# A change to a kernel

A Trainium2 kernel in raw Bass. Each change is traced through the code before it is run; then its result is given, and at the end why.

## The inputs

From the reference program:

~~~python
D_MODEL = 2048
BATCH = 1
SEQ = 256
DEPTH = 1
CHUNK = 64
D_MIX = D_MODEL
D_LRU = D_MIX // 2
N_LRU_HEADS = 8
LRU_HEAD_DIM = D_LRU // N_LRU_HEADS
D_SC = D_MIX - D_LRU
N_SC_GROUPS = 16
SC_GROUP_DIM = D_SC // N_SC_GROUPS
LRU_CONV_W = 4
SC_CONV_W = 3
RG_C = 8.0
D_FF = 5632
EPS = 1e-6
D_IN = 2 * D_LRU + 3 * D_SC
kernel_name = "hybrid_rglru_shortconv_macaron_block"
_drawn_inputs = setup_inputs
def setup_inputs(seed: int = 0) -> dict:
    key = jax.random.key(seed)
    ks = jax.random.split(key, 32)
    f32 = jnp.float32
    def nrm(k, shape, fan_in):
        return jax.random.normal(k, shape, f32) * (fan_in ** -0.5)
    def gain(k, shape):
        return 1.0 + 0.05 * jax.random.normal(k, shape, f32)
    L = DEPTH
    u = jax.random.uniform(ks[20], (L, D_LRU), f32, 0.9, 0.999)
    a0 = u ** (1.0 / RG_C)
    lam = jnp.log(a0) - jnp.log1p(-a0)
    return {
        "x": jax.random.normal(ks[0], (BATCH, SEQ, D_MODEL), f32),
        "ffn1_pre_g": gain(ks[1], (L, D_MODEL)),
        "ffn1_w_gate": nrm(ks[2], (L, D_MODEL, D_FF), D_MODEL),
        "ffn1_w_up": nrm(ks[3], (L, D_MODEL, D_FF), D_MODEL),
        "ffn1_w_down": nrm(ks[4], (L, D_FF, D_MODEL), D_FF),
        "ffn1_post_g": gain(ks[5], (L, D_MODEL)),
        "mix_pre_g": gain(ks[6], (L, D_MODEL)),
        "w_in": nrm(ks[7], (L, D_MODEL, D_IN), D_MODEL),
        "lru_conv_w": nrm(ks[8], (L, LRU_CONV_W, D_LRU), LRU_CONV_W),
        "lru_conv_b": 0.01 * jax.random.normal(ks[9], (L, D_LRU), f32),
        "lru_w_r": nrm(ks[10], (L, N_LRU_HEADS, LRU_HEAD_DIM, LRU_HEAD_DIM), LRU_HEAD_DIM),
        "lru_b_r": 0.01 * jax.random.normal(ks[11], (L, N_LRU_HEADS, LRU_HEAD_DIM), f32),
        "lru_w_i": nrm(ks[12], (L, N_LRU_HEADS, LRU_HEAD_DIM, LRU_HEAD_DIM), LRU_HEAD_DIM),
        "lru_b_i": 0.01 * jax.random.normal(ks[13], (L, N_LRU_HEADS, LRU_HEAD_DIM), f32),
        "lru_lambda": lam,
        "sc_conv_w": nrm(ks[14], (L, SC_CONV_W, D_SC), SC_CONV_W),
        "w_out": nrm(ks[15], (L, D_MIX, D_MODEL), D_MIX),
        "mix_post_g": gain(ks[16], (L, D_MODEL)),
        "ffn2_pre_g": gain(ks[17], (L, D_MODEL)),
        "ffn2_w_gate": nrm(ks[18], (L, D_MODEL, D_FF), D_MODEL),
        "ffn2_w_up": nrm(ks[19], (L, D_MODEL, D_FF), D_MODEL),
        "ffn2_w_down": nrm(ks[21], (L, D_FF, D_MODEL), D_FF),
        "ffn2_post_g": gain(ks[22], (L, D_MODEL)),
    }
def setup_inputs(seed=0):
    import zlib
    import numpy as np
    out = dict(_drawn_inputs(seed))
    spreads = {}
    factors = {'lru_conv_b': 3.309, 'lru_b_r': 64.0, 'lru_b_i': 52.549, 'ffn2_post_g': 3.577}
    for name, (base, spread) in spreads.items():
        noise = np.random.default_rng([zlib.crc32(name.encode()), seed]).standard_normal(out[name].shape)
        drawn = base * np.exp(spread * noise) if base else spread * noise
        out[name] = __import__('jax').numpy.asarray(drawn.astype(out[name].dtype))
    for name, factor in factors.items():
        out[name] = (out[name] * factor).astype(out[name].dtype)
    return out
~~~

## The kernel

This version passes the check below. Parts that the changes do not touch are left out, as marked.

~~~python
import concourse.bass as bass
from concourse import mybir
from contextlib import ExitStack
P = 128
TOK = 2
W = 512
GK = 2
SLOTS = 4
EPS = 1e-6
def hybrid_block_kernel(nc, x, f1_pre, f1_wg, f1_wu, f1_wd, f1_post, mix_pre, w_in, conv_w, conv_b,
                        w_r, b_r, w_i, b_i, lam, sc_w, w_out, mix_post, f2_pre, f2_wg, f2_wu, f2_wd,
                        f2_post, out):
# ... lines 13 to 15 left out
    D, F = f1_wg.shape[1], f1_wg.shape[2]
    DIN = w_in.shape[2]
    DL = lam.shape[1]
    HEADS = w_r.shape[1]
    TAPS_A, TAPS_B = conv_w.shape[1], sc_w.shape[1]
    T = TOK * P
    KD, KF = D // P, F // P
    MC = W // P
    NC = D // W
    FC = F // W
    JC = DL // W
    GP, GF = KD // GK, KF // GK
    assert x.shape == (1, T, D) and DIN == 5 * DL and 2 * DL == D and JC == 2 and HEADS == DL // P
    assert GP == 2 * SLOTS and GF == 22 and NC == 4
# ... lines 30 to 38 stand in the diff
    before, uses, last_use, count = [], [], [None] * SLOTS, [0] * SLOTS
    for g, s in enumerate(slots):
        before.append(last_use[s])
        count[s] += 1
        uses.append(count[s])
        last_use[s] = g
    class Place:
        def __init__(self, g0, it=0, stride=0):
            self.g0, self.it, self.stride = g0, it, stride
        def slot(self, j):
            return slots[self.g0 + j]
        def count(self, j):
            return self.it * self.stride + (self.g0 + j + 1)
        def first(self, j):
            return before[self.g0 + j] is None
        def freed(self, j):
            return self.it * self.stride + (before[self.g0 + j] + 1)
        def loaded(self, j):
            g = self.g0 + j
            per = 16 * (uses[g + self.stride] - uses[g]) if self.stride else 0
            return self.it * per + 16 * uses[g]
    PAIRS = (FC - 1) // 2
    HALVES = 2 * PAIRS
    UNITS = HALVES * GP
    SEVEN = (0, 2, 4, 6)
    NS = len(SEVEN)
    B21, B22, B11, B12 = range(4)
    U2, V4, V3 = range(3)
# ... lines 67 to 75 left out
    FORMS = [slice(FORM[p, name], FORM_END, 6) for p, name in ((0, "D1"), (1, "D1"), (1, "D2"), (0, "S1"), (0, "S2"), (0, "S4"))]
    FORMS.insert(1, slice(FORM[0, "D2"], n_forms))
    NF = len(FORMS)
# ... lines 79 to 84 stand in the diff
    def rows(w):
        return w[0].rearrange("(k p) n -> p k n", p=P)
    ffn_w = {0: (rows(f1_wg), rows(f1_wu), rows(f1_wd)), 1: (rows(f2_wg), rows(f2_wu), rows(f2_wd))}
    w_in_v, w_out_v = rows(w_in), rows(w_out)
    x_v, out_v = rows(x), rows(out)
    keep = nc.dram_tensor("resid_keep", [P, TOK, D], f32, kind="Internal").ap()
    ctx = ExitStack()
    with ctx:
        def sb(name, shape, dt=f32):
            return ctx.enter_context(nc.sbuf_tensor(name, shape, dt))
        def sem(name):
            return ctx.enter_context(nc.semaphore(name))
        ring_at = (nc.sbuf_base + 31) // 32 * 32
        raw = sb("raw", [P, SLOTS, GK, W])
# ... lines 99 to 102 left out
        resid = sb("resid", [P, TOK, D])
        gpost = sb("gpost", [P, D])
        act_g = sb("act_g", [P, TOK, W])
        hid = sb("hid", [P, TOK, W])
        hid_x = sb("hid_x", [P, TOK, W])
# ... lines 108 to 121 left out
        first = (nc.sbuf_base + 31) // 32 * 32
        region_at = first + (ring_at - first) % line
        region_size = 4 * 2 * KF * T
        sb("region", [P, (region_at - first + region_size) // 4])
        def at(name, shape, offset, dt=f32):
            size = 4
            for n in shape[1:]:
# ... lines 129 to 136 stand in the diff
        x32, _ = at("x32", [P, KD, T], o)
        tsum, _ = at("tsum", [P, 2, 3, W], o)
        t_lo, o = at("t_lo", [P, 2, 3, W], o, f32r)
        act_x, o = at("act_x", [P, TOK, W], o)
        assert o <= 4 * KF * T
        def over(name, shape, dt, place):
            return nc.alloc_sbuf_tensor_at(name, shape, dt, offset=place)
        ring = 4 * SLOTS * GK * W
        resid_at = ring_at + 3 * ring + 2 * 4 * KD * T
        u_raw = [over(f"u_raw{n}", [P, 2, 4, W], f32, a) for n, a in enumerate((ring_at, resid_at))]
# ... lines 147 to 152 stand in the diff
            return (act_g, act_x) if q[1] % 2 == 0 else (hid, hid_x)
        def product(q, b):
            return half(q)[b // 2][:, b % 2]
        o = 4 * KD * T
# ... lines 157 to 174 left out
        def bank(n, width=W, start=0):
            if isinstance(n, int):
                return ps[:, n * W + start:n * W + start + width]
            return ps[:, ds(n * W + start, width)]
        def columns(n, width=W):
            return slice(n * width, n * width + width) if isinstance(n, int) else ds(n * width, width)
        def part(t):
            return slice(t * P, t * P + P)
        raw_full = [sem(f"raw_full{s}") for s in range(SLOTS)]
        hi_ready = sem("hi_ready")
        lo_ready = sem("lo_ready")
        w_used = sem("w_used")
        tok0_done = sem("tok0_done")
# ... lines 188 to 190 left out
        heads_in, gpost_in = sem("heads_in"), sem("gpost_in")
# ... lines 192 to 196 left out
        fg_done = sem("fg_done")
# ... lines 198 to 240 left out
        hT_out = sem("hT_out")
# ... lines 242 to 249 stand in the diff
            return lin(q, NS, NS * HALVES * f + n + 1 - (f + 1))
# ... lines 251 to 265 left out
        HI_FIRST = ("split:0 hi:0 split:1 hi:1 split:2 split:3 hi:2 hi:3 split:4 hi:4 split:5 hi:5 "
                    "split:6 split:7 hi:6 hi:7")
        LO_FIRST = HI_FIRST.replace("hi", "lo")
        HI = ("square:0 split:0 hi:0 split:1 split:2 square:1 hi:1 split:3 hi:2 hi:3 split:4 hi:4 "
              "split:5 hi:5 split:6 split:7 hi:6 hi:7")
# ... lines 271 to 276 stand in the diff
        PHASE = ("up1", "in", "up2")
        Z = [(kind, jc) for kinds in (("gate", "lru"), ("c", "x", "b")) for jc in range(JC) for kind in kinds]
        Z_COL = {kind: n * DL for n, kind in enumerate(("lru", "gate", "b", "c", "x"))}
# ... lines 280 to 288 left out
        def _(sync):
            def load(pl, j, src):
                s = pl.slot(j)
# ... lines 292 to 299 stand in the diff
                    sync.dma_start(small_b[row:row + n, :], a).then_inc(small_b_in, 16)
                    row += n
# ... lines 302 to 307 left out
            def load_chunk(pl, w, c, js):
                for j in js:
                    load(pl, j, w[:, GK * j:GK * j + GK, columns(c)])
            def ffn(f):
                up, down = starts[f"up{f + 1}"], starts[f"down{f + 1}"]
                w_gate, w_up, w_down = ffn_w[f]
                for j in range(GP):
                    load_chunk(Place(up), w_gate, 0, [j])
                    for k in (X_LOADS[j] if f == 0 else ()):
                        t, c = BLOCKS[k]
                        sync.dma_start(resid[:, t, columns(c)], x_v[:, t, columns(c)]).then_inc(x_in[k], 16)
                if f == 0:
                    load_small_b()
                for j in range(GP):
                    load_chunk(Place(up + GP), w_up, 0, [j])
                    if f == 1 and j == 3:
                        sync.wait_ge(resid_new, 2 * NBLK)
                        sync.dma_start(keep, resid[:]).then_inc(resid_kept, 16)
# ... lines 326 to 330 left out
                for j in range(GF):
# ... lines 332 to 334 left out
                        sync.wait_ge(unit_used, unit_count(f, (0, HALVES - 1), 5))
                    load_chunk(Place(down), w_down, 0, [j])
# ... lines 337 to 346 stand in the diff
                    if q[1] == 0 and p < 4:
                        old = Place(starts[f"up{f + 1}"])
                        if p < 2:
                            sync.wait_ge(lo_ready, old.count(2 * GP - 3 + 2 * p))
# ... lines 351 to 354 left out
                    first = W + 2 * W * (c // 2)
# ... lines 356 to 359 left out
                    if seven(q, p):
# ... lines 361 to 365 left out
                        sync.dma_start(raw_u[:, B12], w[:, GK * p + 1, cols(1, 1)]).then_inc(pair_raw[n % 2], 16)
                    if q[1] or p >= 4:
                        sync.wait_ge(unit_used, unit_count(f, q, p - 4))
                    if seven(q, p):
                        sync.dma_start(raw_u[:, B21:B22 + 1].rearrange("p n c -> p (n c)"),
                                       w[:, GK * p, cols(0, 2)]).then_inc(unit_raw[p % 4], 16)
# ... lines 372 to 395 left out
        def _(pool):
# ... lines 397 to 424 left out
                def form(name, p):
                    return xf32[:, FORM[p, name]:FORM_END:6, 1]
                def tile(p, k, t):
                    return x32[:, 2 * p + k:KD:4, part(t)]
                base = NF * f
                pool.tensor_tensor(form("D1", 0), tile(0, 1, 0), tile(0, 1, 1), ALU.subtract).then_inc(form_sum, 1)
                pool.tensor_tensor(xf32[:, FORM[0, "D2"], 1], x32[:, 0, part(0)], x32[:, 0, part(1)], ALU.subtract
                                   ).then_inc(form_sum, 1)
                pool.tensor_tensor(form("D1", 1), tile(1, 1, 0), tile(1, 1, 1), ALU.subtract).then_inc(form_sum, 1)
                pool.tensor_tensor(form("D2", 1), tile(1, 0, 0), tile(1, 0, 1), ALU.subtract).then_inc(form_sum, 1)
                pool.tensor_tensor(form("S1", 0), tile(0, 1, 1), tile(0, 0, 1), ALU.add).then_inc(form_sum, 1)
                pool.wait_ge(form_sum, base + 5)
                pool.tensor_tensor(form("S2", 0), form("S1", 0), tile(0, 1, 0), ALU.subtract).then_inc(form_sum, 1)
                pool.wait_ge(form_sum, base + 6)
                pool.tensor_tensor(form("S4", 0), tile(0, 0, 0), form("S2", 0), ALU.subtract).then_inc(form_sum, 1)
            def pair_sums(f):
                for q in range(HALVES):
                    for n, p in enumerate(SEVEN):
                        if not seven((0, q), p):
                            continue
                        first = W + 2 * W * (q // 2)
                        pool.wait_ge(pair_raw[n % 2], pair_count(f, (0, q), n))
                        pool.dma_start(unit(u_raw, p)[:, B12], ffn_w[f][q % 2][:, GK * p + 1, first:first + W],
                                       accum_op=ALU.add).then_inc(pair_sum[n % 2], 16)
# ... lines 449 to 452 left out
            pool.wait_ge(w_used, starts["in"])
# ... lines 454 to 463 left out
        def _(act):
            sc = nc.scalar
            act.dma_start(small_a[:], f1_pre[0].rearrange("(k p) -> k p", p=P)).then_inc(small_a_in, 16)
            act.wait_ge(pool_set, 1)
            sc.activation(act_g[:, 0, 0:1], power[:, 0:1], ACT.Copy).then_inc(table_in, 1)
            act.wait_ge(table_in, 1)
            def split(pl, j):
                s = pl.slot(j)
                act.wait_ge(raw_full[s], pl.loaded(j))
# ... lines 473 to 487 stand in the diff
                act.wait_ge(blk_xp, NBLK * r + k + 1)
                for m in range(MC):
                    f = MC * c + m
                    ins = sc.activation(xT_hi[:, f, part(t)], bank(2 * c + t, P, m * P), ACT.Copy,
                                        scale=cst[:, r * KD + f:r * KD + f + 1])
                ins.then_inc(blk_hi, 1)
# ... lines 494 to 612 left out
            def summed_chunks(g0, n_groups, hook):
                with act.Fori(0, NC - 1) as it:
                    pl = Place(g0 + n_groups, it, n_groups)
                    for j in range(n_groups):
                        if j == hook:
                            act.wait_ge(w_used, pl.count(-1))
                            for t in range(TOK):
                                bank_square(it, t)
                        split(pl, j)
            def ffn(f):
                up, down = starts[f"up{f + 1}"], starts[f"down{f + 1}"]
# ... lines 624 to 630 left out
                for j in range(GF):
# ... lines 632 to 636 left out
                        for n in range(2 * TOK):
                            pair_copy(f, (0, HALVES), n, M5 + n)
# ... lines 639 to 645 stand in the diff
                    act.wait_ge(z_xp, q)
                else:
# ... lines 648 to 651 left out
            def z_take(q):
# ... lines 653 to 656 left out
                for h in range(2):
                    src = bank(XP + h).rearrange("p (m q) -> p m q", q=T)
                    dst = slice(2 * h, 2 * h + 2)
                    if kind == "gate":
                        sc.activation(gl[jc][:, dst], src, ACT.Gelu_apprx_tanh).then_inc(z_taken, 1)
                    elif kind == "lru":
                        sc.copy(xpad[:, dst, pad:], src).then_inc(z_taken, 1)
                    else:
                        sc.copy(cc[:, dst], src).then_inc(z_taken, 1)
# ... lines 666 to 720 left out
        def _(dve):
            ve = nc.vector
            steps = [0]
            def chain(ins):
                steps[0] += 1
                ins.then_inc(step, 1)
                dve.wait_ge(step, steps[0])
            def split(pl, j):
                s = pl.slot(j)
                dve.wait_ge(hi_ready, pl.count(j))
                ve.tensor_tensor(w_lo[:, s], raw[:, s], w_hi[:, s].bitcast(f32), ALU.subtract
# ... lines 732 to 740 stand in the diff
                ve.reduce_sum(tot[:, 0, t:t + 1], sums[:, 0, t], axis=AX.X).then_inc(tot_post, 1)
                dve.wait_ge(tot_post, TOK * d + t + 1)
                ve.tensor_scalar(mean[:, 0, t:t + 1], tot[:, 0, t:t + 1], k / D, k * EPS, ALU.mult, ALU.add
                                 ).then_inc(mean_post, 1)
# ... lines 745 to 753 stand in the diff
                t, c = BLOCKS[k]
                dve.wait_ge(blk_hi, NBLK * r + k + 1)
                for m in range(MC):
                    f = MC * c + m
                    ins = ve.scalar_tensor_tensor(out=xT_lo[:, f, part(t)], in0=bank(2 * c + t, P, m * P),
                                                  scalar=cst[:, r * KD + f:r * KD + f + 1],
                                                  in1=xT_hi[:, f, part(t)].bitcast(f32),
                                                  op0=ALU.mult, op1=ALU.subtract)
# ... lines 762 to 768 stand in the diff
                        split(pl, n)
                    elif what == "lo":
# ... lines 771 to 776 stand in the diff
                        update(r - 1, n, *BLOCKS[n])
            def pre_norm(r):
# ... lines 779 to 781 left out
                ve.tensor_scalar(mean[:, 1, :], tot[:, 1, :], 1 / D, EPS, ALU.mult, ALU.add).then_inc(mean_pre, 1)
            def hidden(f):
                dve.wait_ge(w_used, starts[f"up{f + 1}"] + 2 * GP)
                dve.wait_ge(silu_done, TOK * (f + 1))
                for t in range(TOK):
                    ve.scalar_tensor_tensor(out=hid[:, t], in0=bank(2 + t), scalar=rstd[:, 1, t:t + 1],
                                            in1=act_g[:, t], op0=ALU.mult, op1=ALU.mult).then_inc(hid_done, 1)
            def pair_hidden(f, q, t):
                dve.wait_ge(act_ready, lin(q, 1, TOK * PAIRS * f + t))
                dve.wait_ge(evac, lin(q, EVAC, EVAC * (HALVES * f + 1)))
                ve.scalar_tensor_tensor(out=half(q)[t][:], in0=half(q)[t][:], scalar=rstd[:, 1, t:t + 1],
                                        in1=half((0, 0))[t][:], op0=ALU.mult, op1=ALU.mult).then_inc(pair_hid, 1)
# ... lines 794 to 896 left out
            def summed_chunks(d, g0, n_groups, hook):
                with dve.Fori(0, NC - 1) as it:
                    for j in range(n_groups):
                        if j == hook:
                            for t in range(TOK):
                                gain_bank(d, it, t)
                        split(Place(g0 + n_groups, it, n_groups), j)
            def ffn(f):
                up, down = starts[f"up{f + 1}"], starts[f"down{f + 1}"]
# ... lines 906 to 919 left out
                for j in range(GF):
# ... lines 921 to 925 left out
                        pair_hidden(f, last, 0)
                        pair_hidden(f, last, 1)
# ... lines 928 to 934 stand in the diff
                    dve.wait_ge(small_xp, 2)
                    ve.tensor_copy(cst[:, KD:], bank(7, NB)).then_inc(cst_ready, 1)
# ... lines 937 to 956 left out
            def conv(dst, m, first_col, taps, weights, bias, done=None):
                for k in range(taps):
                    src = xpad[:, m, first_col + k:first_col + k + T]
                    wk = cst[:, weights + HEADS * k:weights + HEADS * k + 1]
                    if k == 0 and bias is not None:
                        ins = ve.tensor_scalar(dst[:, m], src, wk, bias, ALU.mult, ALU.add)
                    elif k == 0:
                        ins = ve.tensor_scalar(dst[:, m], src, wk, None, ALU.mult)
# ... lines 965 to 1025 left out
            def mixer_steps(q, j):
# ... lines 1027 to 1036 left out
                if (q, j) in Y_PART:
                    n = Y_PART[q, j]
                    dve.wait_ge(y_hi, n + 1)
                    ve.tensor_tensor(hT_lo[:, MC * n:MC * n + MC, :], yy[:],
                                     hT_hi[:, MC * n:MC * n + MC, :].bitcast(f32), ALU.subtract).then_inc(y_lo, 1)
# ... lines 1042 to 1046 left out
            for q in range(1, NZ):
                for j in range(GP):
                    mixer_steps(q, j)
                    split(Place(starts["in"] + GP * q), j)
            for j in range(GP):
                mixer_steps(NZ, j)
# ... lines 1053 to 1063 stand in the diff
            def products(pl, j, hi, lo, kt, t, dst, start, stop):
                s = pl.slot(j)
                for k in range(GK):
                    xh, xl = hi[:, kt + k, part(t)], lo[:, kt + k, part(t)]
                    te.matmul(dst, xh, w_hi[:, s, k], start=start and k == 0, stop=False)
                    te.matmul(dst, xh, w_lo[:, s, k], start=False, stop=False)
                    last = te.matmul(dst, xl, w_hi[:, s, k], start=False, stop=stop and k == GK - 1)
                return last
            def group(pl, j, hi, lo, jk, n_groups, banks):
                pe.wait_ge(lo_ready, pl.count(j))
                for t in range(TOK):
                    last = products(pl, j, hi, lo, GK * jk, t, banks[t], jk == 0, jk == n_groups - 1)
                last.then_inc(w_used, 1)
            def last_groups(pl, j0, hi, lo, n_groups, banks, at_group=None, r=None):
                for t in range(TOK):
                    for j in range(j0, n_groups):
                        if r and t == 1 and j == j0 + 2:
                            block_transpose(r, 0)
                        if t == 0:
                            if at_group:
                                at_group(j)
                            pe.wait_ge(lo_ready, pl.count(j))
# ... lines 1086 to 1090 left out
            def block_transpose(r, k):
                t, c = BLOCKS[k]
                if r:
                    pe.wait_ge(resid_new, NBLK * (r - 1) + k + 1)
                else:
                    pe.wait_ge(x_in[k], 16)
                for m in range(MC):
                    last = te.transpose(bank(2 * c + t, P, m * P), resid[:, t, c * W + m * P:c * W + m * P + P],
                                        ident[:])
                last.then_inc(blk_xp, 1)
# ... lines 1101 to 1124 left out
            def summed_chunks(g0, n_groups, r):
                def chunk(pl, n, r=None):
                    banks = (bank(n * 2), bank(n * 2 + 1))
                    for j in range(n_groups - 4):
                        group(pl, j, hT_hi, hT_lo, j, n_groups, banks)
                    last_groups(pl, n_groups - 4, hT_hi, hT_lo, n_groups, banks, r=r)
                with pe.Fori(0, NC - 2) as it:
                    chunk(Place(g0 + n_groups, it, n_groups), it + 1)
                chunk(Place(g0 + (NC - 1) * n_groups), NC - 1, r)
# ... lines 1134 to 1148 left out
            def three(dst, xs, hi, lo, start, stop):
                te.matmul(dst, xs[0], hi, start=start, stop=False)
                te.matmul(dst, xs[0], lo, start=False, stop=False)
                return te.matmul(dst, xs[1], hi, start=False, stop=stop)
# ... lines 1153 to 1156 left out
                def form(name):
                    n = FORM[p, name]
                    return xf[:, n, 0], xf[:, n, 1]
                def raw_of(b):
                    return unit(u_hi, p)[:, b], unit(u_lo, p)[:, b]
                def plain(m, x1, b1, x2, b2):
                    three(bank(m), x1, *raw_of(b1), c == 0 and p == 0, False)
                    return three(bank(m), x2, *raw_of(b2), False, p == GP - 1)
# ... lines 1165 to 1186 left out
                def sum_of(b):
                    return t_hi[:, b], t_lo[:, u, b]
# ... lines 1189 to 1232 left out
            def ffn(f):
                up, down = starts[f"up{f + 1}"], starts[f"down{f + 1}"]
# ... lines 1235 to 1254 left out
                for j in range(GF - 4):
                    hidden_in(j)
                    group(pl, j, hT_hi, hT_lo, j, GF, (bank(0), bank(1)))
                    if j == 3:
# ... lines 1259 to 1265 stand in the diff
                    pe.wait_ge(z_taken, 2 * q)
                for t in range(TOK):
# ... lines 1268 to 1334 left out
~~~

## The check

Each version is built for the chip and then run in the instruction-level simulator with its race detector on. The run must end, and the outputs must be finite and agree with the reference within bounds. A version can fail by a data race, a semaphore race, a deadlock, NaN or inf, wrong values, a read of memory that it has not written, or a refusal by the build. The simulator fills memory that was never written with NaN and refuses most reads of bytes that still belong to an earlier tile.

## Change 1, to the kernel above

~~~diff
--- before.py
+++ after.py
@@ -30,9 +30,10 @@
     four = [j % SLOTS for j in range(GP)]
     short = 2 * (SLOTS - 1)
     odd = [j % (SLOTS - 1) for j in range(short)] + [j % SLOTS for j in range(GF - short)]
+    rest = [(j + 2) % SLOTS for j in range(GF)]
     slots, starts = [], {}
-    for name, n, pattern in (("up1", 2, four), ("down1", NC, odd), ("in", 5 * JC, four),
-                             ("out", NC, four), ("up2", 2, four), ("down2", NC, odd)):
+    for name, n, pattern in (("up1", 2, four), ("down1", 1, odd + rest + four), ("in", 5 * JC, four),
+                             ("out", NC, four), ("up2", 2, four), ("down2", 1, odd + rest + four)):
         starts[name] = len(slots)
         slots += pattern * n
     starts["end"] = len(slots)
@@ -79,6 +80,12 @@
     ROUNDS = TOK + 2 * TOK * PAIRS
     EVAC = 7
     assert FC == 2 * PAIRS + 1 and SEVEN == (0, 2, 4, 6) and NS % 2 == 0
+    DU = GF - SLOTS
+    DS = tuple(range(1, DU - 2, 2))
+    ND = len(DS)
+    N1, N5, N6, N7, N2, N4, N3, N8 = range(8)
+    S1, S2, S4, D1 = range(4)
+    assert GF == 22 and NC == 4 and ND == 8 and DS[-1] == DU - 3
     def lin(q, a, b):
         it, c = q
         return a * c + b if isinstance(it, int) else it * (2 * a) + (a * c + b)
@@ -129,8 +136,8 @@
                 size *= n
             assert offset + size <= region_size
             return nc.alloc_sbuf_tensor_at(name, shape, dt, offset=region_at + offset), offset + size
-        hT_hi, o = at("hT_hi", [P, KF, T], 0, f32r)
-        hT_lo, _ = at("hT_lo", [P, KF, T], o, f32r)
+        hT_all, o = at("hT_all", [P, 2, KF, T], 0, f32r)
+        hT_hi, hT_lo, o = hT_all[:, 0], hT_all[:, 1], o // 2
         hT32, _ = at("hT32", [P, KF, T], o)
         xf, o = at("xf", [P, n_forms, 2, P], 0, f32r)
         xf32, _ = at("xf32", [P, n_forms, 2, P], 0)
@@ -147,6 +154,25 @@
         u_lo = [over(f"u_lo{n}", [P, 2, 4, W], f32r, a) for n, a in enumerate((ring_at, resid_at))]
         u_hi = [over(f"u_hi{n}", [P, 2, 4, W], f32r, a) for n, a in enumerate((ring_at + 2 * ring, ring_at + ring))]
         t_hi = over("t_hi", [P, 3, W], f32r, resid_at + 4 * TOK * D)
+        xT_at, gpost_at = ring_at + 3 * ring, resid_at + 4 * TOK * D
+        xg = over("xg", [P, ND, 4, 2, P], f32r, xT_at)
+        xg32 = over("xg32", [P, ND, 4, 2, P], f32, xT_at)
+        unit_size = 4 * 4 * W
+        d_places = [(resid_at, ring_at + ring), (ring_at, ring_at + 2 * ring),
+                    (resid_at + unit_size, ring_at + ring + unit_size), (ring_at + unit_size, ring_at + 2 * ring + unit_size),
+                    (xT_at, xT_at + unit_size), (xT_at + 2 * unit_size, xT_at + 3 * unit_size)]
+        d_raw = [over(f"d_raw{n}", [P, 4, W], f32, a) for n, (a, _) in enumerate(d_places)]
+        d_lo = [over(f"d_lo{n}", [P, 4, W], f32r, a) for n, (a, _) in enumerate(d_places)]
+        d_hi = [over(f"d_hi{n}", [P, 4, W], f32r, a) for n, (_, a) in enumerate(d_places)]
+        form_tmp = over("form_tmp", [P, 2, ND, P], f32, resid_at + unit_size)
+        rest_of = over("rest_of", [P, TOK, 2, W], f32, region_at)
+        dsum = over("dsum", [P, 3, W], f32, gpost_at)
+        dsum_lo = over("dsum_lo", [P, 3, W], f32r, gpost_at)
+        dsum_hi = over("dsum_hi", [P, 3, W], f32r, gpost_at + 4 * 3 * W)
+        def d_place(p):
+            return p % 4 if p < DU - 2 else p - (DU - 6)
+        def kept(c):
+            return (hid, hid_x)[c]
         def unit(ring_of, p):
             return ring_of[p % 4 // 2][:, p % 2]
         def half(q):
@@ -242,8 +268,23 @@
         x32_done = sem("x32_done")
         form_sum, form_hi, form_lo = sem("form_sum"), sem("form_hi"), sem("form_lo")
         resid_kept, resid_back = sem("resid_kept"), sem("resid_back")
+        d_full = [sem(f"d_full{n}") for n in range(4)]
+        d_hi_done, d_lo_done, d_used = sem("d_hi_done"), sem("d_lo_done"), sem("d_used")
+        d_pair, d_sums = sem("d_pair"), sem("d_sums")
+        dsum_hi_done, dsum_lo_done = sem("dsum_hi_done"), sem("dsum_lo_done")
+        d_form, d_form_hi, d_form_lo = sem("d_form"), sem("d_form_hi"), sem("d_form_lo")
+        n1_done, n1_out = sem("n1_done"), sem("n1_out")
+        n6_done, n7_done = sem("n6_done"), sem("n7_done")
+        rest_ready = sem("rest_ready")
+        rest_added = sem("rest_added")
         def seven(q, p):
             return p in SEVEN and (q[1] > 0 or p > 0)
+        def d_loaded(f, p):
+            return 16 * (f * len(range(p % 4, DU, 4)) + p // 4 + 1)
+        def d_count(f, p):
+            return DU * f + p + 1
+        def ds_count(f, p):
+            return ND * f + DS.index(p) + 1
         def unit_count(f, q, p):
             return lin(q, GP, UNITS * f + p + 1)
         def seven_count(f, q, n):
@@ -271,6 +312,7 @@
         LO = ("post:0 update:0 update:1 split:0 lo:0 split:1 post:1 split:2 update:2 lo:1 update:3 "
               "lo:2 update:4 lo:3 bank:0 update:5 split:4 lo:4 bank:1 update:6 lo:5 split:6 "
               "update:7 split:7 lo:6 lo:7")
+        LO_REST = LO.replace("post:0", "rest:0 post:0").replace("split:1", "rest:1 split:1")
         POOL_SPLITS = ((), (3, 5), (3, 5))
         def order(steps):
             return [(what, int(n)) for what, n in (step.split(":") for step in steps.split())]
@@ -292,8 +334,8 @@
                 if not pl.first(j):
                     sync.wait_ge(lo_ready, pl.freed(j))
                 sync.dma_start(raw[:, s], src).then_inc(raw_full[s], 16)
-            def load_gain(g):
-                sync.dma_start(gpost[:], g.broadcast_to([P, D])).then_inc(gpost_in, 16)
+            def load_gain(g, first=0):
+                sync.dma_start(gpost[:, first:], g[:, first:].broadcast_to([P, D - first])).then_inc(gpost_in, 16)
             def load_small_b():
                 row = 0
                 for a, n in ((mix_pre[0].rearrange("(k p) -> k p", p=P), KD), (f2_pre[0].rearrange("(k p) -> k p", p=P), KD)):
@@ -337,10 +379,30 @@
                     if j == 5:
                         sync.wait_ge(unit_used, unit_count(f, (0, HALVES - 1), 7))
                         load_gain((f1_post, f2_post)[f])
-                    if j == 12:
-                        sync.dma_start(resid[:], keep if f else x_v).then_inc(resid_back, 16)
-                with sync.Fori(0, NC - 1) as it:
-                    load_chunk(Place(down + GF, it, GF), w_down, it + 1, range(GF))
+                pl = Place(down + GF)
+                load_chunk(pl, w_down, 1, range(GF))
+                for p in range(DU):
+                    if p % 2 and p < 4:
+                        sync.wait_ge(lo_ready, pl.count(GF - 4 + p))
+                    elif p == 2:
+                        sync.wait_ge(d_form, 8 * (f + 1))
+                    elif p >= 4:
+                        sync.wait_ge(d_used, d_count(f, p - 4))
+                    sync.dma_start(d_raw[d_place(p)].rearrange("p (k n) c -> p k (n c)", k=GK),
+                                   w_down[:, GK * p:GK * p + GK, 2 * W:4 * W]).then_inc(d_full[p % 4], 16)
+                last = Place(down + 2 * GF)
+                for j in range(2 * SLOTS):
+                    if j == 2:
+                        sync.wait_ge(d_used, d_count(f, DS[-1]))
+                    if j < SLOTS:
+                        sync.dma_start(raw[:, last.slot(j)], w_down[:, GK * (DU + j):GK * (DU + j) + GK, columns(2)]
+                                       ).then_inc(raw_full[last.slot(j)], 16)
+                    else:
+                        load(last, j, w_down[:, GK * (DU + j - SLOTS):GK * (DU + j - SLOTS) + GK, columns(3)])
+                    if j == SLOTS - 1:
+                        load_gain((f1_post, f2_post)[f], 2 * W)
+                        for t in range(TOK):
+                            sync.dma_start(resid[:, t], keep[:, t] if f else x_v[:, t]).then_inc(resid_back, 16)
             def load_half(f, w, q):
                 it, c = q
                 for p in range(GP):
@@ -473,15 +535,17 @@
                 if not pl.first(j):
                     act.wait_ge(w_used, pl.freed(j))
                 sc.copy(w_hi[:, s], raw[:, s]).then_inc(hi_ready, 1)
-            def bank_square(n, t):
-                sc.activation(act_g[:, t], bank(n * 2 + t), ACT.Square,
+            def bank_square(n, t, out=act_g):
+                sc.activation(out[:, t], bank(n * 2 + t), ACT.Square,
                               accum_out=sums[:, 0, t, (slice(n, n + 1) if isinstance(n, int) else ds(n, 1))]
                               ).then_inc(sq_done, 1)
             def last_square(d, t):
-                if t == 0:
-                    act.wait_ge(tok0_done, NC * (d + 1))
+                if d != 1:
+                    act.wait_ge(rest_added, 2 * TOK * (d // 2) + TOK + t + 1)
+                elif t == 0:
+                    act.wait_ge(tok0_done, 2 + NC)
                 else:
-                    act.wait_ge(w_used, starts[("in", "up2", "end")[d]])
+                    act.wait_ge(w_used, starts["up2"])
                 bank_square(NC - 1, t)
             def block_hi(r, k):
                 t, c = BLOCKS[k]
@@ -639,7 +703,51 @@
                     split(Place(down), j)
                     if j % 2 == 0 and j // 2 + 2 < FC:
                         hidden_hi(f, j // 2 + 2)
-                summed_chunks(down, GF, GP)
+                for j in range(GF):
+                    if j == GP:
+                        act.wait_ge(w_used, Place(down).count(GF - 1))
+                        for t in range(TOK):
+                            bank_square(0, t, kept(0))
+                    split(Place(down + GF), j)
+                    if 3 <= j < 11 and j % 2:
+                        form_hi_of_down(f, (j - 3) // 2)
+                down_hi(f, 0)
+                down_hi(f, 1)
+                act.wait_ge(w_used, Place(down + GF).count(GF - 1))
+                for t in range(TOK):
+                    bank_square(1, t, kept(1))
+                for p in DS:
+                    down_hi(f, p + 1)
+                    down_sums_hi(f, p)
+                    down_hi(f, p + 2)
+                    if p == DS[-1]:
+                        act.wait_ge(n1_done, f + 1)
+                        sc.copy(rest_of[:, 0, 0], bank(N1)).then_inc(n1_out, 1)
+                last = Place(down + 2 * GF)
+                for j in range(2 * SLOTS):
+                    split(last, j)
+                for t in range(TOK):
+                    act.wait_ge(rest_added, 2 * TOK * f + t + 1)
+                    bank_square(2, t)
+            def form_hi_of_down(f, n):
+                act.wait_ge(d_form, 8 * f + 2 * n + 2)
+                sc.copy(xg[:, :, n, 0], xg32[:, :, n, 1]).then_inc(d_form_hi, 1)
+            def down_hi(f, p):
+                n = d_place(p)
+                act.wait_ge(d_full[p % 4], d_loaded(f, p))
+                if p < 4:
+                    old = Place(starts[f"down{f + 1}"] + GF)
+                    act.wait_ge(w_used, old.count(GF - 3 + p // 2 * 2))
+                elif p == DU - 1:
+                    act.wait_ge(d_used, d_count(f, DS[-1]))
+                if p in DS:
+                    act.wait_ge(d_pair, ds_count(f, p))
+                sc.copy(d_hi[n][:], d_raw[n][:]).then_inc(d_hi_done, 1)
+            def down_sums_hi(f, p):
+                act.wait_ge(d_sums, 2 * ds_count(f, p))
+                if p > DS[0]:
+                    act.wait_ge(d_used, d_count(f, p - 2))
+                sc.copy(dsum_hi[:], dsum[:]).then_inc(dsum_hi_done, 1)
             def z_scale(q):
                 act.wait_ge(w_used, starts["in"] + GP * (q + 1))
                 if q:
@@ -732,9 +840,9 @@
                                  ).then_inc(lo_ready, 1)
             def gain_bank(d, n, t):
                 dve.wait_ge(sq_done, n * TOK + (TOK * NC * d + t + 1))
-                dve.wait_ge(gpost_in, 16 * (d + 1))
-                ve.tensor_tensor(bank(n * 2 + t), bank(n * 2 + t), gpost[:, columns(n)], ALU.mult
-                                 ).then_inc(fg_done, 1)
+                dve.wait_ge(gpost_in, 16 * ((1, 3, 4)[d] + (d != 1 and n >= 2)))
+                out = kept(n)[:, t] if d != 1 and n < 2 else bank(n * 2 + t)
+                ve.tensor_tensor(out, bank(n * 2 + t), gpost[:, columns(n)], ALU.mult).then_inc(fg_done, 1)
             def post_norm(d, t):
                 k = 1 if d == 1 else 4
                 dve.wait_ge(sq_done, TOK * NC * d + TOK * (NC - 1) + t + 1)
@@ -745,9 +853,9 @@
             def update(d, n, t, c):
                 dve.wait_ge(rstd_post, TOK * d + t + 1)
                 if d != 1:
-                    dve.wait_ge(resid_back, 16 * (d // 2 + 1))
+                    dve.wait_ge(resid_back, 32 * (d // 2 + 1))
                 dve.wait_ge(fg_done, TOK * NC * d + TOK * c + t + 1)
-                ve.scalar_tensor_tensor(out=resid[:, t, columns(c)], in0=bank(2 * c + t),
+                ve.scalar_tensor_tensor(out=resid[:, t, columns(c)], in0=kept(c)[:, t] if d != 1 and c < 2 else bank(2 * c + t),
                                         scalar=rstd[:, 0, t:t + 1], in1=resid[:, t, columns(c)],
                                         op0=ALU.mult, op1=ALU.add).then_inc(resid_new, 1)
             def block_lo(r, k):
@@ -762,7 +870,7 @@
                 ins.then_inc(blk_lo, 1)
             def hand_over(r):
                 pl = Place(starts[PHASE[r]])
-                for what, n in order(LO_FIRST if r == 0 else LO):
+                for what, n in order((LO_FIRST, LO_REST, LO)[r]):
                     if what == "split":
                         if n - 1 in POOL_SPLITS[r]:
                             dve.wait_ge(lo_ready, pl.count(n - 1))
@@ -771,6 +879,8 @@
                         block_lo(r, n)
                     elif what == "post":
                         post_norm(r - 1, n)
+                    elif what == "rest":
+                        add_rest(0, n, NC - 1)
                     elif what == "bank":
                         gain_bank(r - 1, NC - 1, n)
                     else:
@@ -928,7 +1038,101 @@
                     split(Place(down), j)
                     if j % 2 == 0 and j // 2 + 2 < FC:
                         hidden_lo(f, j // 2 + 2)
-                summed_chunks(2 * f, down, GF, GP + 2)
+                for j in range(GF):
+                    if j == GP + 2:
+                        for t in range(TOK):
+                            gain_bank(2 * f, 0, t)
+                    split(Place(down + GF), j)
+                    if 2 <= j < 10:
+                        down_form(f, j - 2)
+                    elif 12 <= j < 16:
+                        down_form_lo(f, j - 12)
+                down_lo(f, 0)
+                down_pair(f, DS[0])
+                for t in range(TOK):
+                    gain_bank(2 * f, 1, t)
+                for p in DS:
+                    down_sums(f, p)
+                    down_lo(f, p)
+                    down_sums_lo(f, p)
+                    down_lo(f, p + 1)
+                    if p < DS[-1]:
+                        down_pair(f, p + 2)
+                down_rest(f)
+                down_lo(f, DU - 1)
+                last = Place(down + 2 * GF)
+                for j in range(2 * SLOTS):
+                    split(last, j)
+                for t in range(TOK):
+                    add_rest(f, t, 2)
+                for t in range(TOK):
+                    gain_bank(2 * f, 2, t)
+            def down_form(f, n):
+                def tile(k, t):
+                    first = GK * DS[0] + k
+                    return hT_all[:, :, first:first + 2 * GK * (ND - 1) + 1:2 * GK, part(t)].bitcast(f32)
+                if n:
+                    dve.wait_ge(d_form, 8 * f + n)
+                if n % 2:
+                    ins = ve.tensor_tensor(xg32[:, :, n // 2, 1], form_tmp[:, 0], form_tmp[:, 1], ALU.add)
+                elif n // 2 == S1:
+                    ins = ve.tensor_tensor(form_tmp[:], tile(1, 1), tile(0, 1), ALU.add)
+                elif n // 2 == S2:
+                    ins = ve.tensor_tensor(form_tmp[:], form_tmp[:], tile(1, 0), ALU.subtract)
+                elif n // 2 == S4:
+                    ins = ve.tensor_tensor(form_tmp[:], tile(0, 0), form_tmp[:], ALU.subtract)
+                else:
+                    ins = ve.tensor_tensor(form_tmp[:], tile(1, 0), tile(1, 1), ALU.subtract)
+                ins.then_inc(d_form, 1)
+            def down_form_lo(f, n):
+                dve.wait_ge(d_form_hi, 4 * f + n + 1)
+                ve.tensor_tensor(xg[:, :, n, 1], xg32[:, :, n, 1], xg[:, :, n, 0].bitcast(f32), ALU.subtract
+                                 ).then_inc(d_form_lo, 1)
+            def down_lo(f, p):
+                n = d_place(p)
+                dve.wait_ge(d_hi_done, d_count(f, p))
+                if p in DS:
+                    dve.wait_ge(d_sums, 2 * ds_count(f, p))
+                ve.tensor_tensor(d_lo[n][:], d_raw[n][:], d_hi[n][:].bitcast(f32), ALU.subtract).then_inc(d_lo_done, 1)
+            def down_pair(f, p):
+                b = d_raw[d_place(p)]
+                dve.wait_ge(d_full[p % 4], d_loaded(f, p))
+                ve.tensor_tensor(b[:, B12], b[:, B11], b[:, B12], ALU.add).then_inc(d_pair, 1)
+            def down_sums(f, p):
+                b = d_raw[d_place(p)]
+                dve.wait_ge(d_pair, ds_count(f, p))
+                if p > DS[0]:
+                    dve.wait_ge(d_used, d_count(f, p - 2))
+                else:
+                    dve.wait_ge(fg_done, TOK * NC * 2 * f + 2 * TOK)
+                ve.tensor_tensor(dsum[:, U2], b[:, B12], b[:, B22], ALU.subtract).then_inc(d_sums, 1)
+                dve.wait_ge(d_sums, 2 * ds_count(f, p) - 1)
+                ve.tensor_tensor(dsum[:, V4:V3 + 1], b[:, B21:B11 + 1:2], dsum[:, U2:U2 + 1].broadcast_to([P, 2, W]),
+                                 ALU.subtract).then_inc(d_sums, 1)
+            def down_sums_lo(f, p):
+                dve.wait_ge(dsum_hi_done, ds_count(f, p))
+                ve.tensor_tensor(dsum_lo[:], dsum[:], dsum_hi[:].bitcast(f32), ALU.subtract).then_inc(dsum_lo_done, 1)
+            def down_rest(f):
+                n11, n12, n21, n22 = (rest_of[:, t, n] for t in range(TOK) for n in range(2))
+                dve.wait_ge(n1_out, f + 1)
+                dve.wait_ge(n6_done, f + 1)
+                ve.tensor_tensor(n12, bank(N6), n11, ALU.add).then_inc(rest_ready, 1)
+                dve.wait_ge(n7_done, f + 1)
+                dve.wait_ge(rest_ready, 4 * f + 1)
+                ve.tensor_tensor(n21, n12, bank(N7), ALU.subtract).then_inc(rest_ready, 1)
+                ve.tensor_tensor(n12, bank(N5), n12, ALU.subtract).then_inc(rest_ready, 1)
+                dve.wait_ge(rest_ready, 4 * f + 2)
+                ve.tensor_tensor(n22, bank(N5), n21, ALU.subtract).then_inc(rest_ready, 1)
+            def add_rest(f, t, c):
+                pl = Place(starts[f"down{f + 1}"] + 2 * GF)
+                dve.wait_ge(rest_ready, 4 * (f + 1))
+                if c == 2:
+                    dve.wait_ge(w_used, pl.count(SLOTS - 1))
+                elif t == 0:
+                    dve.wait_ge(tok0_done, (2 + NC) * f + 2)
+                else:
+                    dve.wait_ge(w_used, pl.count(2 * SLOTS - 1))
+                ve.tensor_tensor(bank(2 * c + t), bank(2 * c + t), rest_of[:, t, c - 2], ALU.add).then_inc(rest_added, 1)
             def softplus(what):
                 s, q, neg, w, w2 = (soft[:, n] for n in range(5))
                 if what == "lambda":
@@ -1053,11 +1257,14 @@
                 split(Place(starts["out"]), j)
             summed_chunks(1, starts["out"], GP, 5)
             ffn(1)
+            add_rest(1, 0, NC - 1)
             for t in range(TOK):
                 post_norm(2, t)
                 gain_bank(2, NC - 1, t)
                 for c in range(NC):
                     update(2, NC * t + c, t, c)
+                    if t == 0 and c == 0:
+                        add_rest(1, 1, NC - 1)
         @block.tensor
         def _(pe):
             te = nc.tensor
@@ -1259,7 +1466,70 @@
                         for n in range(2 * TOK):
                             pair_transpose(f, (0, HALVES), n, M5 + n)
                 last_groups(pl, GF - 4, hT_hi, hT_lo, GF, (bank(0), bank(1)), hidden_in)
-                summed_chunks(down, GF, None if f else 1)
+                pl = Place(down + GF)
+                for j in range(GF):
+                    group(pl, j, hT_hi, hT_lo, j, GF, (bank(2), bank(3)))
+                for p in range(DU):
+                    down_unit(f, p)
+                down_last(f, Place(down + 2 * GF), None if f else 1)
+            def down_unit(f, p):
+                a12, a22, a11, a21 = ((hT_hi[:, GK * p + k, part(t)], hT_lo[:, GK * p + k, part(t)])
+                                      for k in range(GK) for t in range(TOK))
+                b21, b22, b11, b12 = ((d_hi[d_place(p)][:, b], d_lo[d_place(p)][:, b]) for b in (B21, B22, B11, B12))
+                end = p == DS[-1]
+                def plain(n, x1, b1, x2, b2):
+                    three(bank(n), x1, *b1, p == 0, False)
+                    return three(bank(n), x2, *b2, False, False)
+                pe.wait_ge(d_lo_done, d_count(f, p))
+                if p not in DS:
+                    plain(N8, a21, b12, a22, b22)
+                    plain(N2, a11, b11, a12, b21)
+                    plain(N3, a11, b12, a12, b22)
+                    plain(N4, a21, b11, a22, b21).then_inc(d_used, 1)
+                    return
+                first = p == DS[0]
+                def form(n):
+                    return xg[:, DS.index(p), n, 0], xg[:, DS.index(p), n, 1]
+                def sum_of(b):
+                    return dsum_hi[:, b], dsum_lo[:, b]
+                if first:
+                    pe.wait_ge(fg_done, TOK * NC * 2 * f + TOK)
+                last = three(bank(N1), a11, *b11, first, end)
+                if end:
+                    last.then_inc(n1_done, 1)
+                three(bank(N2), a12, *b21, False, False)
+                if first:
+                    pe.wait_ge(d_form_lo, 4 * (f + 1))
+                three(bank(N3), form(S4), *b22, False, False)
+                three(bank(N5), form(S1), *b12, first, end)
+                if first:
+                    pe.wait_ge(fg_done, TOK * NC * 2 * f + 2 * TOK)
+                pe.wait_ge(dsum_lo_done, ds_count(f, p))
+                last = three(bank(N6), form(S2), *sum_of(U2), first, end)
+                if end:
+                    last.then_inc(n6_done, 1)
+                last = three(bank(N7), form(D1), *sum_of(V3), first, end)
+                if end:
+                    last.then_inc(n7_done, 1)
+                three(bank(N4), a22, *sum_of(V4), False, False).then_inc(d_used, 1)
+            def down_last(f, pl, r):
+                for j in range(SLOTS):
+                    pe.wait_ge(lo_ready, pl.count(j))
+                    for t in range(TOK):
+                        last = products(pl, j, hT_hi, hT_lo, GK * (DU + j), t, bank((N2, N4)[t]), False, j == SLOTS - 1)
+                    last.then_inc(w_used, 1)
+                for t in range(TOK):
+                    for j in range(SLOTS, 2 * SLOTS):
+                        if r and t == 1 and j == SLOTS + 3:
+                            block_transpose(r, 0)
+                        if t == 0:
+                            pe.wait_ge(lo_ready, pl.count(j))
+                        last = products(pl, j, hT_hi, hT_lo, GK * (DU + j - SLOTS), t, bank((N3, N8)[t]), False,
+                                        j == 2 * SLOTS - 1)
+                        if t == TOK - 1:
+                            last.then_inc(w_used, 1)
+                    if t == 0:
+                        last.then_inc(tok0_done, 1)
             def z_transpose(q):
                 pe.wait_ge(z_out, TOK * (q + 1))
                 if q:
~~~

### Trace

1. Hunks in order.
   - Slot table: "down1"/"down2" become `odd + rest + four`, 22+22+8 = 52 groups.
   - Constants: DU=18, DS=1,3..15, ND=8, banks N1,N5,N6,N7,N2,N4,N3,N8 = 0..7.
   - `hT_all` replaces hT_hi/hT_lo.
   - Overlays: xg on xT; d_raw/d_lo/d_hi on ring, resid and xT; form_tmp on resid; rest_of on region; dsum on gpost and act_g.
   - Semaphores: d_full[4], d_used, d_form, rest_added and others; count helpers; `LO_REST`.
   - Sync: partial gain reload, 18 unit loads, 8 last groups, resid in two DMAs.
   - Act: `bank_square(out)`, `last_square`, down_hi, dsum_hi, n1 copy.
   - DVE: gain_bank into kept, forms, pairs, sums, down_rest, add_rest, changed hand_over and tail.
   - PE: chunk 1 by `group`, then down_unit and down_last.

2. Slots. `odd` ends 0,1,2,3; `rest` starts 2,3,0,1 and its j=18..21 sit in slots 0..3; `four` follows. `freed` for rest j=0 is group 20, for j=2 group 18. PE gives w_used 22 + 22 + (4+4) = 52 and the splits match, so `starts["in"]` stays consistent.

3. Are the algebra and column names right? Tiles: k0t0=a12, k0t1=a22, k1t0=a11, k1t1=a21; raw halves are B21,B22 then B11,B12. S1=a21+a22, S2=S1−a11, S4=a12−S2, D1=a11−a21, P=B11+B12, U2=P−B22, V4=B21−U2, V3=B11−U2.
   - C21: N6+N1−N7 = a21B11+a22U2, plus a22V4, gives a21B11+a22B21.
   - C12: N5−(N6+N1)+S4B22 = a11B12+a12B22.
   - C22: N5−n21 = a21B12+a22B22.
   - C11: N1+a12B21.

   The outputs land in banks 4,5,6,7 = `bank(2*c+t)`, and rest_of[t,c-2] matches. The values agree.

4. Forms. `first = GK*DS[0]+k` is 2+k, step 4, eight tiles, which are units 1,3..15. Is hT complete when DVE reads it at split j=2? That split waits hi_ready, act waits w_used of group 18, and the printed `last_groups` call passes `hidden_in`. In its left-out tail the w_used place is not visible; rest j=0 and j=1 additionally demand groups 20 and 21, which consume the last hidden block. Hence all hidden writes precede. The d_form chain waits every earlier form, so reuse of form_tmp is ordered. Each operand has at most three free dimensions, within the three-dimensional patterns of the tensor_tensor layout.

5. Overlay bytes. A unit is 8192 bytes, two 4096-byte slots.
   - p=1 raw takes raw slots 0,1: sync waits lo_ready count(19), the splits of those slots. p=3 waits count(21).
   - p=0 goes to resid's first half with no wait in its own branch. Could an up unit still be there? Sync earlier waited `unit_count(f, (0, HALVES - 1), 7)`, after unit 6; closed.
   - p=2 overwrites form_tmp: waits d_form 8(f+1).
   - d_hi for p=0,1 waits w_used count(19), for p=2,3 count(21).
   - A middle unit, p=9: the load waits d_used 6, that is, unit 5.

6. Do p=16 and 17 destroy xg while in use? xg has 4096 bytes per DS unit. p=16 raw covers entries 0,1 (units 1,3) and its hi covers units 5,7; the load waits d_used 13, past unit 12. p=17 raw covers units 9,11 after d_used 14, past unit 13; its hi covers units 13,15, and act waits d_used for 15. This closes by unit number.

7. dsum is 6144 bytes, dsum_hi the next 6144, reaching through all of act_g. The first sum waits fg_done 4, so gains 0 and 1 are consumed. Later sums and dsum_hi wait d_used of p−2. Columns 2,3 of the gain return after sync waited d_used of 15. gpost_in reads 16,32 | 48 | 64,80, matching `(1,3,4)[d]` plus one. bank_square 0 and 1 write hid and hid_x only after chunks 0 and 1, when their transposes are finished.

8. Cross-engine progress, first trip: DVE pairs 1; act copies 1, squares bank 1; DVE gains, sums 1; act copies 2, sums_hi 1; DVE lo 1, sums_lo 1, lo 2, pair 3; act copies 3. A later trip: sums 3 needs d_used 2, which PE gives from d_lo_done 2 and dsum_lo_done 1. Last trip: act 16, sums 15, 17, then N1; DVE lo 16, then down_rest waits n1_out, then lo 17. PE meets 16 and 17 only afterwards, and N1, N6, N7 were signalled at 15. No cycle appears. d_lo and d_hi counts go in order 0..17.

9. PSUM. Banks 0,1 restart after fg_done 16f+2, banks 2,3 after 16f+4; banks 4..7 start at p=0 with `start`, everything later accumulates. The Trainium skill's PSUM page says first_mm clears its whole bank and quadrants; each group owns a bank, so none clears another. down_rest reads banks 1,2,3 after n7_done, with one PSUM operand per instruction. Its third operation overwrites n12, which the second reads; the RAW on n12 is waited through rest_ready.

10. Counts: each ffn now gives tok0_done 2, the mixer 4, so 2, 6, 8 match `(2+NC)*f+2` and `2+NC`. rest_added is 1..4 and 5..8; last_square wants 3,4 and 7,8. resid_back is 32 and 64.

11. Hand-over: could `rest:1` deadlock against block_transpose(1,0)? PE waits resid_new 1 inside t=1, and `update:0` comes before `rest:1`; PE then finishes group 7. Act's `split:0` needs only w_used of group j=4, already given. `lo:0` needs blk_hi, which act reaches after blk_xp. The tail for f=1 has r=None.

12. Is rest_of, region bytes 0..8191, lost before the late addition? It covers hT_hi tiles 0..7, used by units 0..3, long past at n1_done. Pool resumes at w_used `starts["in"]`; its targets are left out, though mixer places start after `o = 4 * KD * T`, byte 16384. No printed write hits the 8192 bytes that early.

13. Last sync groups: raw slots 0,1 were unit 13's, covered by p=17's wait on d_used 14; slots 2,3 were unit 15's, covered by the j=2 wait. The resid reload stands behind that wait too, and units 12 and 14 were its last users.

14. No fault follows from the printed lines. The riskiest access is p=17's placement over live xg; `act.wait_ge(d_used, d_count(f, DS[-1]))` closes it. The left-out mixer lines beside rest_of leave some doubt. The forecast is that the version passes.

Verdict before the run: it passes the check (chance of passing: 81 in 100).

### Result

The version passed the check. It also gave the right result on a Trainium2 chip.

## Why change 1 passed

A near version read memory that it had not written, or went out of bounds:

~~~text
RuntimeError: Attempt to read data for sbuf tensor hall_65 (id: 45) accessed memory that's potentially conflicting with
  - hT_hi_49 (line 138, 
~~~

From that version to this one (the hunks that bear on the fault; 16 others are left out):

~~~diff
--- before.py
+++ after.py
@@ -137,6 +137,6 @@
             assert offset + size <= region_size
             return nc.alloc_sbuf_tensor_at(name, shape, dt, offset=region_at + offset), offset + size
-        hT_hi, o = at("hT_hi", [P, KF, T], 0, f32r)
-        hT_lo, _ = at("hT_lo", [P, KF, T], o, f32r)
+        hT_all, o = at("hT_all", [P, 2, KF, T], 0, f32r)
+        hT_hi, hT_lo, o = hT_all[:, 0], hT_all[:, 1], o // 2
         hT32, _ = at("hT32", [P, KF, T], o)
         xf, o = at("xf", [P, n_forms, 2, P], 0, f32r)
@@ -155,5 +155,4 @@
         u_hi = [over(f"u_hi{n}", [P, 2, 4, W], f32r, a) for n, a in enumerate((ring_at + 2 * ring, ring_at + ring))]
         t_hi = over("t_hi", [P, 3, W], f32r, resid_at + 4 * TOK * D)
-        hall, _ = at("hall", [P, 2, KF, T], 0)
         xT_at, gpost_at = ring_at + 3 * ring, resid_at + 4 * TOK * D
         xg = over("xg", [P, ND, 4, 2, P], f32r, xT_at)
@@ -1062,9 +1065,11 @@
                     split(last, j)
                 for t in range(TOK):
+                    add_rest(f, t, 2)
+                for t in range(TOK):
                     gain_bank(2 * f, 2, t)
             def down_form(f, n):
                 def tile(k, t):
                     first = GK * DS[0] + k
-                    return hall[:, :, first:first + 2 * GK * (ND - 1) + 1:2 * GK, part(t)]
+                    return hT_all[:, :, first:first + 2 * GK * (ND - 1) + 1:2 * GK, part(t)].bitcast(f32)
                 if n:
                     dve.wait_ge(d_form, 8 * f + n)
~~~

The riskiest new read is in `down_form`. It takes hi and lo of eight tiles in one operand, which needs a view spanning two buffers that other instructions write.

In the near version that view was a separate tensor, `hall, _ = at("hall", [P, 2, KF, T], 0)`, laid over `hT_hi` and `hT_lo`. Nothing shown writes under the name `hall`, and the read was refused: `sbuf tensor hall_65` "potentially conflicting with" `hT_hi_49`. The message names that pair, and the rule comes from it and the stated check: most reads, through a new name, of bytes that still belong to another tile are refused.

Here `hT_all` is the one allocation, `hT_hi, hT_lo, o = hT_all[:, 0], hT_all[:, 1], o // 2` are slices of it, and `tile` reads `hT_all[...].bitcast(f32)`. Writer and reader thus share a tensor, and `o // 2` keeps the old offset for later places.

The other overlays that the change adds are read under a name that wrote them: `xg32[..., 1]` by DVE, then `xg` halves by `form_hi_of_down` and `down_form_lo`; `rest_of` by act and DVE.

The added `add_rest(f, t, 2)` lines in the near diff do not touch the refused read; whether they fix anything is not shown by a run of their own.

The trace in hindsight. The forecast was right. No step asks under which name `down_form` reads the hi/lo tiles; step 4 asks only whether they are complete, so the near version's risk was not closed. Steps 3, 5, 6 and 8 recount correctly.

Step 9 is false in a detail: "reads banks 1,2,3 after n7_done". The first operation reads `bank(N6)`, bank 2, after `n6_done`, before the wait on `n7_done`; that is safe because N6 ends at unit 15.

Steps 4, 7, 10 and 12 lean partly on left-out lines (the tail of `last_groups`, the transposes, the mixer places). The pass settles step 14's doubt about the mixer lines for the simulator run, and the chip gave the right result.

To carry over. When a change reads existing buffers through one wider view, check that the view is a slice or bitcast of the tensor the writers use, not a second allocation at the same address.
